# A change to a kernel

A Trainium2 kernel in Tile. Each change is traced through the code before it is run; then its result is given, and at the end why.

## The inputs

From the reference program:

~~~python
D_MODEL = 2048
BATCH = 1
SEQ = 256
DEPTH = 1
FOX_HEADS = 8
FOX_HEAD_DIM = 128
FOX_WIDTH = FOX_HEADS * FOX_HEAD_DIM
NSA_HEADS = 8
NSA_KV_GROUPS = 2
NSA_HPG = NSA_HEADS // NSA_KV_GROUPS
NSA_QK_DIM = 192
NSA_V_DIM = 128
NSA_WIDTH = NSA_HEADS * NSA_V_DIM
CMP_BLOCK = 32
CMP_STRIDE = 16
CMP_HIDDEN = 256
SEL_BLOCK = 64
SEL_TOPK = 16
SEL_LOCAL = 2
FORCE_SCORE = 1.0e4
WINDOW = 512
Q_BLOCK = 128
SEL_Q_CHUNK = 32
KV_K = NSA_KV_GROUPS * NSA_QK_DIM
KV_V = NSA_KV_GROUPS * NSA_V_DIM
D_FF = -(-(8 * D_MODEL) // (3 * 256)) * 256
RMS_EPS = 1e-6
IN_SPLITS = (FOX_WIDTH, FOX_WIDTH, FOX_WIDTH, FOX_HEADS,
             NSA_HEADS * NSA_QK_DIM, KV_K, KV_V, KV_K, KV_V, KV_K, KV_V,
             3 * NSA_HEADS, D_MODEL, D_MODEL)
D_IN = sum(IN_SPLITS)
kernel_name = "hybrid_fox_nsa_gated_parallel_block"
_drawn_inputs = setup_inputs
def setup_inputs(seed: int = 0) -> dict:
    key = jax.random.key(seed)
    ks = jax.random.split(key, 24)
    f32 = jnp.float32
    L = DEPTH
    def nrm(k, shape, fan_in):
        return jax.random.normal(k, shape, f32) * fan_in ** -0.5
    def gain(k, shape):
        return 1.0 + 0.02 * jax.random.normal(k, shape, f32)
    return {
        "x": jax.random.normal(ks[0], (BATCH, SEQ, D_MODEL), f32),
        "norm_attn": gain(ks[1], (L, D_MODEL)),
        "w_in": nrm(ks[2], (L, D_MODEL, D_IN), D_MODEL),
        "fox_f_bias": 3.0 + 0.1 * jax.random.normal(ks[3], (L, FOX_HEADS), f32),
        "fox_q_gain": gain(ks[4], (L, FOX_HEAD_DIM)),
        "fox_k_gain": gain(ks[5], (L, FOX_HEAD_DIM)),
        "nsa_q_gain": gain(ks[6], (L, NSA_QK_DIM)),
        "nsa_kc_gain": gain(ks[7], (L, NSA_QK_DIM)),
        "nsa_ks_gain": gain(ks[8], (L, NSA_QK_DIM)),
        "nsa_kw_gain": gain(ks[9], (L, NSA_QK_DIM)),
        "cmp_pe_k": 0.02 * jax.random.normal(ks[10], (L, CMP_BLOCK, NSA_QK_DIM), f32),
        "cmp_w1_k": nrm(ks[11], (L, CMP_BLOCK * NSA_QK_DIM, CMP_HIDDEN), CMP_BLOCK * NSA_QK_DIM),
        "cmp_w2_k": nrm(ks[12], (L, CMP_HIDDEN, NSA_QK_DIM), CMP_HIDDEN),
        "cmp_pe_v": 0.02 * jax.random.normal(ks[13], (L, CMP_BLOCK, NSA_V_DIM), f32),
        "cmp_w1_v": nrm(ks[14], (L, CMP_BLOCK * NSA_V_DIM, CMP_HIDDEN), CMP_BLOCK * NSA_V_DIM),
        "cmp_w2_v": nrm(ks[15], (L, CMP_HIDDEN, NSA_V_DIM), CMP_HIDDEN),
        "w_up_fox": nrm(ks[16], (L, FOX_WIDTH, D_MODEL), FOX_WIDTH),
        "w_up_nsa": nrm(ks[17], (L, NSA_WIDTH, D_MODEL), NSA_WIDTH),
        "w_out": nrm(ks[18], (L, D_MODEL, D_MODEL), D_MODEL),
        "norm_ffn": gain(ks[19], (L, D_MODEL)),
        "w_ffn_gate": nrm(ks[20], (L, D_MODEL, D_FF), D_MODEL),
        "w_ffn_up": nrm(ks[21], (L, D_MODEL, D_FF), D_MODEL),
        "w_ffn_down": nrm(ks[22], (L, D_FF, D_MODEL), D_FF),
    }
def setup_inputs(seed=0):
    import zlib
    import numpy as np
    out = dict(_drawn_inputs(seed))
    spreads = {}
    factors = {'norm_attn': 6.419,
     'fox_f_bias': 4.567,
     'fox_q_gain': 8.0,
     'fox_k_gain': 8.0,
     'nsa_q_gain': 8.0,
     'nsa_kc_gain': 8.0,
     'nsa_ks_gain': 8.0,
     'nsa_kw_gain': 8.0,
     'cmp_pe_k': 8.0,
     'cmp_pe_v': 43.274,
     'norm_ffn': 4.047}
    for name, (base, spread) in spreads.items():
        noise = np.random.default_rng([zlib.crc32(name.encode()), seed]).standard_normal(out[name].shape)
        drawn = base * np.exp(spread * noise) if base else spread * noise
        out[name] = __import__('jax').numpy.asarray(drawn.astype(out[name].dtype))
    for name, factor in factors.items():
        out[name] = (out[name] * factor).astype(out[name].dtype)
    return out
~~~

## The kernel

This version passes the check below. Parts that the changes do not touch are left out, as marked.

~~~python
from collections import deque
from contextlib import ExitStack
import concourse.bass as bass
import concourse.tile as tile
from concourse import mybir
from concourse.masks import make_identity
from concourse._compat import with_exitstack
F32 = mybir.dt.float32
F32R = mybir.dt.float32r
AF = mybir.ActivationFunctionType
ALU = mybir.AluOpType
AX = mybir.AxisListType
P = 128
D = 2048
KB = D // P
T = 256
NT = T // P
DFF = 5632
EPS = 1e-6
NEG = -1.0e30
FH, FD = 8, 128
NH, DK, DV = 8, 192, 128
NCB, STRIDE, CBLK, CHID = 15, 16, 32, 256
OFF_FQ, OFF_FK, OFF_FV, OFF_FL, OFF_NQ = 0, 1024, 2048, 3072, 3080
OFF_KC, OFF_VC, OFF_KS, OFF_VS, OFF_KW, OFF_VW = 4616, 5000, 5256, 5640, 5896, 6280
OFF_NG, OFF_GA, OFF_GB = 6536, 6560, 8608
RAW_BUFS, SPLIT_BUFS = 6, 5
LOAD_AHEAD, SPLIT_AHEAD = 8, 4
class Chunk:
    def __init__(self, src, nkb, n, mm, pre=None, done=None, need=None):
        self.src, self.nkb, self.n, self.mm = src, nkb, n, mm
        self.pre, self.done, self.need = pre, done, need
        self.raw = self.hi = self.lo = None
class Task:
    def __init__(self, gen):
        self.gen, self.wait, self.over = gen, 0, False
    def step(self):
        try:
            self.wait = next(self.gen) or 1
        except StopIteration:
            self.over = True
@with_exitstack
def hybrid_block(ctx: ExitStack, tc: tile.TileContext, x, norm_attn, w_in, fox_f_bias,
# ... lines 44 to 49 left out
     w_up_fox, w_up_nsa, w_out, norm_ffn, w_ffn_gate, w_ffn_up, w_ffn_down, out) = (
# ... lines 51 to 55 left out
    const = ctx.enter_context(tc.tile_pool(name="const", bufs=1))
    wpool = ctx.enter_context(tc.tile_pool(name="wpool", bufs=1))
    big = ctx.enter_context(tc.tile_pool(name="big", bufs=12))
    work = ctx.enter_context(tc.tile_pool(name="work", bufs=1))
    dram = ctx.enter_context(tc.tile_pool(name="dram", bufs=1, space=bass.MemoryType.DRAM))
    psum = ctx.enter_context(tc.tile_pool(name="psum", bufs=1, space=bass.MemoryType.PSUM))
    ctx.enter_context(tc.manual_schedule())
    uid = [0]
    def nm(s):
        uid[0] += 1
        return f"{s}_{uid[0]}"
    def u8(shape, dt=F32):
        return big.tile(shape, dt, tag="u8", name=nm("u8"), bufs=12)
    def wk(shape, tag, bufs, dt=F32):
        return work.tile(shape, dt, tag=tag, name=nm(tag), bufs=bufs)
    def bank(tag):
        tag = "acc" if tag == "acc" else "m"
        return psum.tile([P, 512], F32, tag=tag, name=nm(tag), bufs=4)
    xin = [u8([P, D]) for _ in range(NT)]
    def load_x(q):
        for t in range(NT):
            nc.sync.dma_start(xin[t][:, q * 512:(q + 1) * 512], x[t * P:(t + 1) * P, q * 512:(q + 1) * 512])
    vna = work.tile([16, P], F32, tag="pt", name="vna", bufs=2)
    nc.scalar.dma_start(vna, norm_attn.rearrange("(k p) -> k p", p=P))
    vec = work.tile([46, P], F32, tag="pt", name="vec", bufs=2)
    nc.vector.memset(vec, 0.0)
    nc.scalar.dma_start(vec[16:32, :], norm_ffn.rearrange("(k p) -> k p", p=P))
    row = lambda a: a.rearrange("(o p) -> o p", o=1)
    nc.scalar.dma_start(vec[32:33, :], row(fox_q_gain))
    nc.scalar.dma_start(vec[33:34, :], row(fox_k_gain))
    for j, g in enumerate((nsa_q_gain, nsa_kc_gain, nsa_ks_gain, nsa_kw_gain)):
        nc.scalar.dma_start(vec[34 + j:35 + j, :], row(g[0:P]))
        nc.scalar.dma_start(vec[38 + j:39 + j, 0:DK - P], row(g[P:DK]))
    pek = work.tile([16, 384], F32, tag="p3", name="pek", bufs=2)
    nc.scalar.dma_start(pek, cmp_pe_k.rearrange("(j i) d -> j (i d)", i=2))
    pev = work.tile([32, P], F32, tag="p3", name="pev", bufs=2)
    nc.scalar.dma_start(pev, cmp_pe_v)
    fbias = const.tile([P, FH], F32, name="fbias")
    nc.scalar.dma_start(fbias, fox_f_bias.partition_broadcast(P))
    ident = const.tile([P, P], F32, name="ident")
    make_identity(nc, ident)
    chunks = []
    tasks = []
    def spawn(gen):
        tk = Task(gen)
        tasks.append(tk)
        return tk
    def finish(tk):
        while not tk.over:
            tk.step()
        if tk in tasks:
            tasks.remove(tk)
    def slot():
        for tk in list(tasks):
            if tk.over:
                continue
            tk.wait -= 1
            if tk.wait <= 0:
                tk.step()
        tasks[:] = [tk for tk in tasks if not tk.over]
    def load(ch):
        ch.raw = wpool.tile([P, 1024], F32, tag="raw", name=nm("raw"), bufs=RAW_BUFS)
        nc.sync.dma_start(ch.raw[:, :ch.nkb * ch.n].rearrange("p (k n) -> p k n", k=ch.nkb),
                          ch.src.rearrange("(k p) n -> p k n", p=P))
    def split(ch):
        m = ch.nkb * ch.n
        hi = wpool.tile([P, 1024], F32R, tag="hi", name=nm("hi"), bufs=SPLIT_BUFS)
        lo = wpool.tile([P, 1024], F32R, tag="lo", name=nm("lo"), bufs=SPLIT_BUFS)
        nc.scalar.activation(hi[:, :m], ch.raw[:, :m], AF.Copy)
        nc.vector.tensor_tensor(lo[:, :m], ch.raw[:, :m], hi[:, :m].bitcast(F32), op=ALU.subtract)
        ch.hi = hi[:, :m].rearrange("p (k n) -> p k n", k=ch.nkb)
        ch.lo = lo[:, :m].rearrange("p (k n) -> p k n", k=ch.nkb)
    def gemm(src, c0, n, nkb, stat, done, need=None, order_last=False):
        accs = []
        res = []
        for kb0 in range(0, nkb, 2):
            first, last = kb0 == 0, kb0 + 2 >= nkb
            def pre(first=first):
                if first:
                    accs.extend(bank("acc") for _ in range(NT))
            def mm(ch, kb0=kb0, first=first, last=last):
                def one(t, j):
                    kb = kb0 + j
                    h, l = stat(kb, t, 0), stat(kb, t, 1)
                    o = accs[t][:, :n]
                    nc.tensor.matmul(o, h, ch.hi[:, j], start=first and j == 0, stop=False)
                    nc.tensor.matmul(o, h, ch.lo[:, j], start=False, stop=False)
                    nc.tensor.matmul(o, l, ch.hi[:, j], start=False, stop=last and j == 1)
                if last:
                    for t in range(NT):
                        for j in range(2):
                            one(t, j)
                else:
                    for j in range(2):
                        for t in range(NT):
                            one(t, j)
            fin = (lambda: done(accs)) if last else None
            nd = (lambda kb0=kb0: need(kb0)) if need else None
            res.append(Chunk(src[kb0 * P:(kb0 + 2) * P, c0:c0 + n], 2, n, mm, pre, fin, nd))
        return res
    vecT = const.tile([P, 46 + 48 + 32], F32, name="vecT")
    VA, VF, VQ, VK, VNA, VNB, VPK, VPV = 0, 16, 32, 33, 34, 38, 46, 94
    base = const.tile([P, 384], F32, name="base")
    maskF = const.tile([P, 384], F32, name="maskF")
    tri = const.tile([P, 256], F32, name="tri")
    slope = [2.0 ** -(h + 1) for h in range(NH)]
    nhalf = const.tile([P, 16], F32, name="nhalf")
    nc.gpsimd.memset(nhalf, -0.5)
    rx = const.tile([P, NT], F32, name="rx")
    rh = const.tile([P, NT], F32, name="rh")
    def constants():
        for o, t, n in ((0, 0, P), (P, 1, T)):
            nc.gpsimd.iota(base[:, o:o + n], pattern=[[1, n]], base=-t * P, channel_multiplier=-1,
                           allow_small_or_imprecise_dtypes=True)
            nc.gpsimd.memset(maskF[:, o:o + n], 0.0)
            for m in (base, maskF):
                nc.gpsimd.affine_select(out=m[:, o:o + n], in_=m[:, o:o + n], pattern=[[-1, n]],
                                        compare_op=ALU.is_ge, fill=NEG, base=t * P, channel_multiplier=1)
        nc.gpsimd.memset(tri, 1.0)
        nc.gpsimd.affine_select(out=tri[:, 0:P], in_=tri[:, 0:P], pattern=[[1, P]],
                                compare_op=ALU.is_ge, fill=0.0, base=0, channel_multiplier=-1)
    tp = bank("tp")
# ... lines 178 to 180 left out
        tp = bank("tp")
# ... lines 182 to 186 left out
    def act_tiles(n):
        return [None] * n
    def stat_of(tiles):
        return lambda kb, t, part: tiles[kb // 4][:, part, kb % 4, t * P:(t + 1) * P]
    def transpose_gain(dst, srcs, q, gcol):
        for half in range(2):
            b = bank("tp")
            for j in range(2):
                for t in range(NT):
                    c = q * 512 + (half * 2 + j) * P
                    nc.tensor.transpose(b[:, (j * 2 + t) * P:(j * 2 + t + 1) * P], srcs[t][:, c:c + P], ident)
            for j in range(2):
                k = half * 2 + j
                g = vecT[:, gcol + q * 4 + k:gcol + q * 4 + k + 1]
                s = b[:, j * 256:(j + 1) * 256]
                nc.scalar.activation(dst[:, 0, k], s, AF.Copy, scale=g)
                nc.vector.scalar_tensor_tensor(dst[:, 1, k], s, g, dst[:, 0, k].bitcast(F32),
                                               op0=ALU.mult, op1=ALU.subtract)
# ... lines 205 to 219 left out
    def row_ssq(dst, src):
        junk = wk([P, 512], "qs", 4)
        nc.scalar.activation(junk[:, :src.shape[-1]], src, AF.Square, accum_out=dst)
    xT = [u8([P, 2, 4, T], F32R) for _ in range(4)]
    def x_norm():
        ss = wk([P, 16], "sm", 12)
        yield 1
        for q in range(4):
            for t in range(NT):
                row_ssq(ss[:, t * 4 + q:t * 4 + q + 1], xin[t][:, q * 512:(q + 1) * 512])
            if q < 3:
                yield 1 if q == 2 else 2
        s2 = wk([P, 16], "sm", 12)
        nc.vector.tensor_reduce(s2[:, :NT], ss[:, :8].rearrange("p (t q) -> p t q", t=NT), axis=AX.X, op=ALU.add)
        rstd_from(rx, s2[:, :NT], D)
        vectors()
        yield 4
        constants()
    spawn(x_norm())
    st = {}
    def head_norm(acc, t, c0, nh, dk, scale):
        ss = wk([P, 16], "sm", 12)
        for j in range(nh):
            junk = wk([P, 512], "qs", 4)
            nc.scalar.activation(junk[:, :dk], acc[:, c0 + j * dk:c0 + (j + 1) * dk], AF.Square,
                                 scale=rx[:, t:t + 1], accum_out=ss[:, j:j + 1])
        r = wk([P, 16], "sm", 12)
        rstd_from(r[:, :nh], ss[:, :nh], dk)
        cf = wk([P, 16], "sm", 12)
        nc.vector.tensor_scalar(cf[:, :nh], r[:, :nh], rx[:, t:t + 1], float(scale), op0=ALU.mult, op1=ALU.mult)
        qs = wk([P, 512], "qs", 4)
        nc.vector.tensor_tensor(qs[:, :nh * dk].rearrange("p (h d) -> p h d", h=nh),
                                acc[:, c0:c0 + nh * dk].rearrange("p (h d) -> p h d", h=nh),
                                cf[:, :nh].unsqueeze(2).to_broadcast([P, nh, dk]), op=ALU.mult)
        return qs
    def fox_qk(accs, dst, h0, scale, gcol):
        qs = [head_norm(accs[t], t, 0, 4, FD, scale) for t in range(NT)]
        yield 2
        for t in range(NT):
            b = bank("tp")
            for j in range(4):
                nc.tensor.transpose(b[:, j * P:(j + 1) * P], qs[t][:, j * P:(j + 1) * P], ident)
            nc.scalar.activation(dst[:, h0:h0 + 4, t * P:(t + 1) * P], b.rearrange("p (h c) -> p h c", h=4),
                                 AF.Copy, scale=vecT[:, gcol:gcol + 1])
            yield 1
    def nsa_qk(accs, c0, nh, scale, gi, dsta, dstb):
        qs = [head_norm(accs[t], t, c0, nh, DK, scale) for t in range(NT)]
        yield 2
        for t in range(NT):
            b = bank("tp")
            for j in range(nh):
                nc.tensor.transpose(b[:, j * P:(j + 1) * P], qs[t][:, j * DK:j * DK + P], ident)
                nc.tensor.transpose(b[:64, (2 + j) * P:(3 + j) * P], qs[t][:, j * DK + P:(j + 1) * DK], ident)
            b3 = b.rearrange("p (h c) -> p h c", h=4)
            nc.scalar.activation(dsta(t), b3[:, :nh], AF.Copy, scale=vecT[:, VNA + gi:VNA + gi + 1])
            nc.vector.tensor_scalar(dstb(t), b3[:64, 2:2 + nh], vecT[:64, VNB + gi:VNB + gi + 1], None, op0=ALU.mult)
            yield 1
    def put(eng, dst, src, t):
        if eng == "a":
            nc.scalar.activation(dst, src, AF.Copy, scale=rx[:, t:t + 1])
        else:
            nc.vector.tensor_scalar(dst, src, rx[:, t:t + 1], None, op0=ALU.mult)
    kTa = const.tile([P, 2, 512], F32, name="kTa")
    kTb = const.tile([64, 2, 512], F32, name="kTb")
    vsw = const.tile([P, NT, 2, 2, DV], F32, name="vsw")
    def kv1(accs):
        tok = st["tok"] = u8([P, NT, 1024])
        for t in range(NT):
            put("a", tok[:, t, 0:512], accs[t], t)
            g3 = accs[t][:, 0:384].rearrange("p (g d) -> p g d", g=2)
            ext = tok[:, t, 640:896].rearrange("p (g d) -> p g d", g=2)
            put("v", ext[:, :, 0:64], g3[:, :, P:DK], t)
            put("v", ext[:, :, 64:P], g3[:, :, 0:64], t)
    def kv2(accs):
        tok = st["tok"]
        for t in range(NT):
            put("v", tok[:, t, 512:640], accs[t][:, 0:P], t)
        spawn(nsa_qk(accs, P, 2, 1.0, 2, lambda t: kTa[:, :, t * P:(t + 1) * P],
                     lambda t: kTb[:, :, t * P:(t + 1) * P]))
        st["xa"] = spawn(build_xa())
    def kv3(accs):
        for t in range(NT):
            put("v", vsw[:, t, 0].rearrange("p g d -> p (g d)"), accs[t][:, 0:256], t)
        spawn(nsa_qk(accs, 256, 1, 1.0, 3, lambda t: kTa[:, 0:1, 256 + t * P:256 + (t + 1) * P],
                     lambda t: kTb[:, 0:1, 256 + t * P:256 + (t + 1) * P]))
    def kv4(accs):
        for t in range(NT):
            put("v", vsw[:, t, 1].rearrange("p g d -> p (g d)"), accs[t][:, DK:DK + 256], t)
        st["gate"] = spawn(nsa_gates([accs[t][:, DK + 256:DK + 280] for t in range(NT)]))
        spawn(nsa_qk(accs, 0, 1, 1.0, 3, lambda t: kTa[:, 1:2, 256 + t * P:256 + (t + 1) * P],
                     lambda t: kTb[:, 1:2, 256 + t * P:256 + (t + 1) * P]))
    gcmp = const.tile([P, NT, NH], F32, name="gcmp")
    gsw = const.tile([P, NH, 4], F32, name="gsw")
    def nsa_gates(srcs):
        e = wk([P, NT, 24], "sg", 2)
        for t in range(NT):
            put("v", e[:, t], srcs[t], t)
        nc.scalar.activation(e, e, AF.Exp, scale=-1.0)
        nc.vector.tensor_scalar(e, e, 1.0, None, op0=ALU.add)
        g = wk([P, NT, 24], "sg", 2)
        nc.vector.reciprocal(g, e)
        g4 = g.rearrange("p t (h c) -> p t h c", c=3)
        nc.vector.tensor_copy(gcmp, g4[:, :, :, 0])
        for j, (t, c) in enumerate(((1, 1), (1, 2), (0, 1), (0, 2))):
            nc.vector.tensor_copy(gsw[:, :, j], g4[:, t, :, c])
        yield 1
    def build_xa():
        tok = st["tok"]
        yield 1
        tT = u8([P, 4, 2, T])
        for y in range(4):
            b = bank("tp")
            for g in range(2):
                for t in range(NT):
                    c = (g * DK, 640 + g * P, g * DK + 64, 384 + g * P)[y]
                    nc.tensor.transpose(b[:, (g * 2 + t) * P:(g * 2 + t + 1) * P], tok[:, t, c:c + P], ident)
            nc.vector.tensor_copy(tT[:, y].rearrange("p g t -> p (g t)"), b)
            yield 1
        xa = st["xa_t"] = []
        for a in range(2):
            raw = wk([P, 8, 3, 30], "p3", 2)
            for g in range(2):
                for y, lo, hi, par in ((0, 0, P, 0), (1, 0, 64, 0), (1, 64, P, 1), (2, 0, P, 1)):
                    src = tT[lo:hi, y, g].rearrange("p (n j i) -> p j n i", j=8, i=2)[:, :, a:a + 15, par]
                    pe = vecT[lo:hi, VPK + 16 * y + 8 * a:VPK + 16 * y + 8 * a + 8]
                    nc.vector.tensor_tensor(raw[lo:hi, :, y, g * 15:(g + 1) * 15], src,
                                            pe.unsqueeze(2).to_broadcast([hi - lo, 8, 15]), op=ALU.add)
            yield 1
            xt = u8([P, 24, 60], F32R)
            r2 = raw.rearrange("p j y n -> p (j y) n")
            nc.scalar.activation(xt[:, :, 0:30], r2, AF.Copy)
            nc.vector.tensor_tensor(xt[:, :, 30:60], r2, xt[:, :, 0:30].bitcast(F32), op=ALU.subtract)
            xa.append(xt)
            yield 1
        xt = u8([P, 32, 60], F32R)
        for a in range(2):
            raw = wk([P, 16, 30], "p3", 2)
            for g in range(2):
                src = tT[:, 3, g].rearrange("p (n i) -> p i n", i=16)[:, :, a:a + 15]
                pe = vecT[:, VPV + 16 * a:VPV + 16 * a + 16]
                nc.vector.tensor_tensor(raw[:, :, g * 15:(g + 1) * 15], src,
                                        pe.unsqueeze(2).to_broadcast([P, 16, 15]), op=ALU.add)
            sl = slice(16 * a, 16 * a + 16)
            nc.scalar.activation(xt[:, sl, 0:30], raw, AF.Copy)
            nc.vector.tensor_tensor(xt[:, sl, 30:60], raw, xt[:, sl, 0:30].bitcast(F32), op=ALU.subtract)
            yield 1
        xa.append(xt)
    cacc = wk([60, 2, CHID], "pt", 2)
    def cmp_chunks():
        res = []
        for which, w1, nkb in ((0, cmp_w1_k, 48), (1, cmp_w1_v, 32)):
            for kb0 in range(0, nkb, 4):
                def mm(ch, which=which, kb0=kb0):
                    xt = st["xa_t"][2] if which else st["xa_t"][kb0 // 24]
                    o = bank("O")[:60, :CHID]
                    for j in range(4):
                        s = xt[:, kb0 + j if which else (kb0 + j) % 24]
                        nc.tensor.matmul(o, s, ch.hi[:, j], start=j == 0, stop=False)
                        nc.tensor.matmul(o, s, ch.lo[:, j], start=False, stop=j == 3)
                    if kb0 == 0:
                        nc.vector.tensor_copy(cacc[:, which], o)
                    else:
                        nc.vector.tensor_tensor(cacc[:, which], o, cacc[:, which], op=ALU.add)
                last = kb0 + 4 == nkb
                fin = (lambda which=which: st.__setitem__(("cmp", which), spawn(cmp_finish(which)))) if last else None
                res.append(Chunk(w1[kb0 * P:(kb0 + 4) * P, :], 4, CHID, mm, None, fin,
                                 lambda: [st["xa"]]))
        return res
    kcTa = const.tile([P, 2, 15], F32, name="kcTa")
    kcTb = const.tile([64, 2, 15], F32, name="kcTb")
    vcg = const.tile([15, 2, DV], F32, name="vcg")
    def cmp_finish(which):
        yield 1
        b = bank("tp")
        for c in range(2):
            nc.tensor.transpose(b[:, c * 60:(c + 1) * 60], cacc[:, which, c * P:(c + 1) * P], ident[:60, :60])
        hs = wk([P, 2, 60], "qs", 4)
        nc.scalar.activation(hs.rearrange("p c n -> p (c n)"), b[:, 0:120], AF.Copy)
        pre = wk([P, 2, 30], "cs", 4)
        nc.vector.tensor_tensor(pre, hs[:, :, 0:30], hs[:, :, 30:60], op=ALU.add)
        e = wk([P, 2, 30], "cs", 4)
        nc.scalar.activation(e, pre, AF.Exp, scale=-1.0)
        nc.vector.tensor_scalar(e, e, 1.0, None, op0=ALU.add)
        rc = wk([P, 2, 30], "cs", 4)
        nc.vector.reciprocal(rc, e)
        hid = wk([P, 2, 30], "cs", 4)
        nc.vector.tensor_tensor(hid, pre, rc, op=ALU.mult)
        w2 = cmp_w2_v if which else cmp_w2_k
        nd = DV if which else DK
        wt = wk([P, 2, DK], "qs", 4)
        nc.scalar.dma_start(wt[:, :, :nd], w2.rearrange("(c p) n -> p c n", p=P))
        yield 2
        if which:
            b = bank("tp")
            for g in range(2):
                for c in range(2):
                    nc.tensor.matmul(b[:15, g * DV:(g + 1) * DV], hid[:, c, g * 15:(g + 1) * 15],
                                     wt[:, c, :DV], start=c == 0, stop=c == 1)
            nc.vector.tensor_copy(vcg.rearrange("p g d -> p (g d)"), b[:15, :2 * DV])
            return
        b = bank("tp")
        for c in range(2):
            nc.tensor.matmul(b[:30, :DK], hid[:, c], wt[:, c], start=c == 0, stop=c == 1)
        ss = wk([P, 16], "sm", 12)
        kn = wk([P, 512], "qs", 4)
# ... lines 425 to 438 left out
    cq = const.tile([P, NT, FH], F32, name="cq")
    def fox_decay(srcs):
# ... lines 441 to 446 left out
        nc.scalar.activation(u, az, AF.Exp, scale=-1.0)
# ... lines 448 to 461 left out
        lf = wk([P, NT, FH], "fd", 8)
        nc.vector.scalar_tensor_tensor(lf, z, 0.0, p, op0=ALU.min, op1=ALU.subtract)
        yield 2
        b = bank("tp")
        nc.tensor.matmul(b[:FH, 0:T], lf[:, 0], tri, start=True, stop=False)
        nc.tensor.matmul(b[:FH, P:T], lf[:, 1], tri[:, 0:P], start=False, stop=True)
        nc.tensor.matmul(b[:, 256:264], tri[:, 0:P], lf[:, 0], start=True, stop=True)
        nc.tensor.matmul(b[:, 264:272], tri[:, P:T], lf[:, 0], start=True, stop=False)
        nc.tensor.matmul(b[:, 264:272], tri[:, 0:P], lf[:, 1], start=False, stop=True)
        nct = wk([FH, T], "qs", 4)
        nc.vector.tensor_scalar(nct, b[:FH, 0:T], -1.0, None, op0=ALU.mult)
        nc.vector.tensor_copy(cq.rearrange("p t h -> p (t h)"), b[:, 256:272])
        cd = dram.tile([FH, T], F32, name="cd")
        nc.scalar.dma_start(cd, nct)
        st["cbc"] = u8([P, FH, T])
        nc.scalar.dma_start(st["cbc"], cd.partition_broadcast(P))
    def softmax_parts(parts, coef):
        n = len(parts)
        mx = wk([P, 4], "mx", 4)
        sm = wk([P, 4], "mx", 4)
        for j, (s, b, o) in enumerate(parts):
            nc.vector.tensor_tensor_reduce(out=o, in0=s, in1=b, scale=-1.0, scalar=3.0e38, op0=ALU.add,
                                           op1=ALU.min, accum_out=mx[:, j:j + 1])
            nc.scalar.activation(o, o, AF.Exp, bias=mx[:, j:j + 1], scale=-1.0, accum_out=sm[:, j:j + 1])
        nc.vector.tensor_scalar(sm[:, :n], sm[:, :n], 1e-30, None, op0=ALU.max)
        rc = wk([P, 4], "mx", 4)
        nc.vector.reciprocal(rc[:, :n], sm[:, :n])
        if coef is not None:
            nc.vector.tensor_tensor(rc[:, :n], rc[:, :n], coef, op=ALU.mult)
        for j, (s, b, o) in enumerate(parts):
            nc.vector.tensor_scalar(o, o, rc[:, j:j + 1], None, op0=ALU.mult)
    def put_oT(dst, h, o):
        nc.scalar.activation(dst[0][:, h], o[:, :T], AF.Copy)
        nc.vector.tensor_tensor(dst[1][:, h], o[:, :T], dst[0][:, h].bitcast(F32), op=ALU.subtract)
    def fox_attention():
        qT, kT, v, cbc = st["fqT"], st["fkT"], st["fv"], st["cbc"]
        oT = st["oTf"] = [u8([P, FH, T], F32R) for _ in range(2)]
        pb, pt = {}, {}
        for s in range(FH + 2):
            h = s - 2
            if h >= 0:
                o = bank("O")
                nc.tensor.matmul(o[:, 0:T], v[:, 0, h * FD:(h + 1) * FD], pt[h][:, 0:T], start=True, stop=False)
                nc.tensor.matmul(o[:, P:T], v[:, 1, h * FD:(h + 1) * FD], pt[h][:, T:384], start=False, stop=True)
                put_oT(oT, h, o)
            h = s - 1
            if 0 <= h < FH:
                b = bank("tp")
                for j in range(3):
                    nc.tensor.transpose(b[:, j * P:(j + 1) * P], pb[h][:, j * P:(j + 1) * P], ident)
                pt[h] = wk([P, 1024], "pt", 2)
                nc.vector.tensor_copy(pt[h][:, 0:384], b[:, 0:384])
            h = s
            if h < FH:
                bf = wk([P, 384], "bias", 1)
                nc.vector.scalar_tensor_tensor(bf[:, 0:P], cbc[:, h, 0:P], cq[:, 0, h:h + 1], maskF[:, 0:P],
                                               op0=ALU.add, op1=ALU.add)
                nc.vector.scalar_tensor_tensor(bf[:, P:384], cbc[:, h], cq[:, 1, h:h + 1], maskF[:, P:384],
                                               op0=ALU.add, op1=ALU.add)
                sc = bank("S")
                nc.tensor.matmul(sc[:, 0:P], qT[:, h, 0:P], kT[:, h, 0:P], start=True, stop=True)
                nc.tensor.matmul(sc[:, P:384], qT[:, h, P:T], kT[:, h, 0:T], start=True, stop=True)
                pb[h] = wk([P, 768], "p3", 2)
                softmax_parts([(sc[:, P:384], bf[:, P:384], pb[h][:, P:384]),
                               (sc[:, 0:P], bf[:, 0:P], pb[h][:, 0:P])], None)
            yield 3
    pc = const.tile([P, NT, NH, NCB], F32, name="pc")
    def nsa_compressed():
        qa, qb = st["nqa"], st["nqb"]
        bc = wk([P, NT, NCB], "bc", 1)
        mk = wk([P, NT, NCB], "bm", 1)
        nc.gpsimd.iota(bc, pattern=[[-P, NT], [STRIDE, NCB]], base=CBLK - 1, channel_multiplier=-1,
                       allow_small_or_imprecise_dtypes=True)
        nc.gpsimd.memset(mk, 1.0)
        nc.gpsimd.affine_select(out=mk, in_=mk, pattern=[[P, NT], [-STRIDE, NCB]], compare_op=ALU.is_ge,
                                fill=0.0, base=-(CBLK - 1), channel_multiplier=1)
        nc.gpsimd.affine_select(out=bc, in_=bc, pattern=[[P, NT], [-STRIDE, NCB]], compare_op=ALU.is_ge,
                                fill=NEG, base=-(CBLK - 1), channel_multiplier=1)
        b = bank("S")
        b4 = b[:, 0:NT * NH * NCB].rearrange("p (t h n) -> p t h n", t=NT, h=NH)
        for t in range(NT):
            for h in range(NH):
                g = h // 4
                nc.tensor.matmul(b4[:, t, h], qa[:, h, t * P:(t + 1) * P], kcTa[:, g], start=True, stop=False)
                nc.tensor.matmul(b4[:, t, h], qb[:, h, t * P:(t + 1) * P], kcTb[:, g], start=False, stop=True)
        for h in range(NH):
            nc.vector.scalar_tensor_tensor(pc[:, :, h], bc, slope[h], b4[:, :, h], op0=ALU.mult, op1=ALU.add)
        yield 1
        mx = wk([P, NT, NH], "fd", 8)
        nc.vector.tensor_reduce(mx, pc, axis=AX.X, op=ALU.max)
        bb = [P, NT, NH, NCB]
        nc.vector.tensor_tensor(pc, pc, mx.unsqueeze(3).to_broadcast(bb), op=ALU.subtract)
        nc.scalar.activation(pc, pc, AF.Exp)
        nc.vector.tensor_tensor(pc, pc, mk.unsqueeze(2).to_broadcast(bb), op=ALU.mult)
        sm = wk([P, NT, NH], "fd", 8)
        nc.vector.tensor_reduce(sm, pc, axis=AX.X, op=ALU.add)
        nc.vector.tensor_scalar(sm, sm, 1e-30, None, op0=ALU.max)
        rc = wk([P, NT, NH], "fd", 8)
        nc.vector.reciprocal(rc, sm)
        nc.vector.tensor_tensor(rc, rc, gcmp, op=ALU.mult)
# ... lines 562 to 567 left out
        pb, pt = {}, {}
# ... lines 569 to 614 left out
    def fox_evac(key, gcol, h0, scale):
        def done(accs):
            if key not in st:
                st[key] = u8([P, FH, T])
            st.setdefault("qk", []).append(spawn(fox_qk(accs, st[key], h0, scale, gcol)))
        return done
    def fv_evac(c0):
        def done(accs):
            if "fv" not in st:
                st["fv"] = u8([P, NT, 1024])
            for t in range(NT):
                put("av"[t], st["fv"][:, t, c0:c0 + 512], accs[t], t)
        return done
    def nq_evac(h0, c0):
        def done(accs):
            if "nqa" not in st:
                st["nqa"] = u8([P, NH, T])
                st["nqb"] = u8([64, NH, T])
            if c0:
                st["decay"] = spawn(fox_decay([accs[t][:, 0:8] for t in range(NT)]))
            st.setdefault("nq", []).append(spawn(nsa_qk(
                accs, c0, 2, DK ** -0.5, 0, lambda t: st["nqa"][:, h0:h0 + 2, t * P:(t + 1) * P],
                lambda t: st["nqb"][:, h0:h0 + 2, t * P:(t + 1) * P])))
        return done
    sx = stat_of(xT)
    def proj(c0, n, done, **kw):
        return gemm(w_in, c0, n, KB, sx, done, **kw)
    def x_part(kb0):
        if kb0 % 4 == 0:
            transpose_gain(xT[kb0 // 4], xin, kb0 // 4, VA)
        return []
    stream = []
    stream += proj(OFF_KC, 512, kv1, need=x_part) + proj(OFF_KC + 512, 512, kv2)
    mid = []
    for i in range(2):
        mid += proj(OFF_FQ + 512 * i, 512, fox_evac("fqT", VQ, 4 * i, FD ** -0.5))
    for i in range(2):
        mid += proj(OFF_FK + 512 * i, 512, fox_evac("fkT", VK, 4 * i, 1.0))
    mid += proj(OFF_FL, 8 + 2 * DK, nq_evac(0, 8))
    for i in range(2):
        mid += proj(OFF_FV + 512 * i, 512, fv_evac(512 * i))
    cq_chunks = deque(cmp_chunks())
    for i, ch in enumerate(mid):
        stream.append(ch)
        if i >= 16 and i % 2 and cq_chunks:
            stream.append(cq_chunks.popleft())
    stream += list(cq_chunks)
    def start_fox(accs_done):
        def done(accs):
            accs_done(accs)
            for tk in st["qk"] + [st["decay"]]:
                finish(tk)
            st["fox"] = spawn(fox_attention())
        return done
    stream[-1].done, prev_done = None, stream[-1].done
    def mid_end():
        if prev_done:
            prev_done()
        for tk in st["qk"] + [st["decay"]]:
            finish(tk)
        st["fox"] = spawn(fox_attention())
    stream[-1].done = mid_end
    stream += proj(OFF_VS, 448, kv3) + proj(OFF_KW + DK, 472, kv4)
    for i in range(1, 4):
        done = nq_evac(2 * i, 0)
        if i == 3:
            def done(accs, f=done):
                f(accs)
                st["nsa_ready"] = True
        stream += proj(OFF_NQ + 384 * i, 384, done)
    ga = []
    def ga_evac(i):
        def done(accs):
            if i == 0:
                ga.extend(u8([P, D]) for _ in range(NT))
                for tk in st["nq"] + [st["gate"], st["cmp", 0], st["cmp", 1], st["fox"]]:
                    finish(tk)
                st["nsa"] = spawn(nsa_attention())
            for t in range(NT):
                put("av"[t], ga[t][:, i * 512:(i + 1) * 512], accs[t], t)
            if i == 3:
                for t in range(NT):
                    nc.scalar.activation(ga[t], ga[t], AF.Sigmoid)
        return done
    for i in range(4):
        stream += proj(OFF_GA + 512 * i, 512, ga_evac(i))
    def up_a_evac(i):
        def done(accs):
            sl = slice(i * 512, (i + 1) * 512)
            for t in range(NT):
                nc.vector.tensor_tensor(ga[t][:, sl], accs[t], ga[t][:, sl], op=ALU.mult)
        return done
    def stat_o(key):
        return lambda kb, t, part: st[key][part][:, kb, t * P:(t + 1) * P]
# ... lines 709 to 713 left out
        def done(accs):
            st["gb"] = []
            for t in range(NT):
                g = wk([P, 512], "qs", 4)
                nc.scalar.activation(g, accs[t], AF.Sigmoid, scale=rx[:, t:t + 1])
                st["gb"].append(g)
        return done
    def merge(i, gb, ms):
        yield 1
        mT[i] = u8([P, 2, 4, T], F32R)
        yield from transpose_plain(mT[i], ms)
    def up_b_evac(i):
        def done(accs):
            ms = []
            for t in range(NT):
                m = st["gb"][t]
                nc.vector.tensor_tensor(m, accs[t], m, op=ALU.mult)
                nc.vector.tensor_tensor(m, m, ga[t][:, i * 512:(i + 1) * 512], op=ALU.add)
                ms.append(m)
            mtask[i] = spawn(merge(i, st["gb"], ms))
        return done
    for i in range(4):
        stream += proj(OFF_GB + 512 * i, 512, gb_evac(i))
        stream += gemm(w_up_nsa, i * 512, 512, 8, stat_o("oTn"), up_b_evac(i),
                       need=lambda kb0: [st["nsa"]])
    hs = []
    hT = [None] * 4
    htask = {}
    hss = const.tile([P, NT, 4], F32, name="hss")
    xre = {}
    def load_xre(i):
        xre[i] = [wk([P, 512], "qs", 4) for _ in range(NT)]
        for t in range(NT):
            nc.scalar.dma_start(xre[i][t], x[t * P:(t + 1) * P, i * 512:(i + 1) * 512])
    def h_tail(i):
        yield 1
        hT[i] = u8([P, 2, 4, T], F32R)
        transpose_gain(hT[i], hs, i, VF)
    def out_evac(i):
        def done(accs):
            if i == 0:
                hs.extend(u8([P, D]) for _ in range(NT))
            sl = slice(i * 512, (i + 1) * 512)
            load_xre(i)
            for t in range(NT):
                nc.vector.tensor_tensor(hs[t][:, sl], accs[t], xre[i][t], op=ALU.add)
                row_ssq(hss[:, t, i:i + 1], hs[t][:, sl])
            if i == 3:
                s2 = wk([P, 16], "sm", 12)
                nc.vector.tensor_reduce(s2[:, :NT], hss, axis=AX.X, op=ALU.add)
                rstd_from(rh, s2[:, :NT], D)
            htask[i] = spawn(h_tail(i))
# ... lines 766 to 772 left out
        def done(accs):
            st["fg"] = []
            for t in range(NT):
                g = wk([P, 512], "qs", 4)
                nc.scalar.activation(g, accs[t], AF.Silu, scale=rh[:, t:t + 1])
                st["fg"].append(g)
        return done
    def hid_tail(f, gs):
        yield 1
        hid[f] = u8([P, 2, 4, T], F32R)
        yield from transpose_plain(hid[f], gs)
    def up_evac(f):
        def done(accs):
            gs = st["fg"]
            for t in range(NT):
                nc.vector.scalar_tensor_tensor(gs[t], accs[t], rh[:, t:t + 1], gs[t], op0=ALU.mult, op1=ALU.mult)
            ftask[f] = spawn(hid_tail(f, gs))
        return done
    def down_evac(i, final):
        def done(accs):
            sl = slice(i * 512, (i + 1) * 512)
            for t in range(NT):
                nc.vector.tensor_tensor(hs[t][:, sl], accs[t], hs[t][:, sl], op=ALU.add)
                if final:
                    nc.sync.dma_start(out[t * P:(t + 1) * P, sl], hs[t][:, sl])
        return done
    sh = stat_of(hT)
    for f0, f1 in ((0, 6), (6, 11)):
        for f in range(f0, f1):
            nd = lambda kb0: [htask[kb0 // 4]]
            stream += gemm(w_ffn_gate, f * 512, 512, KB, sh, gate_evac(f), need=nd)
            stream += gemm(w_ffn_up, f * 512, 512, KB, sh, up_evac(f), need=nd)
        for i in range(4):
            stream += gemm(w_ffn_down[f0 * 512:f1 * 512, :], i * 512, 512, (f1 - f0) * 4,
                           lambda kb, t, part, f0=f0: hid[f0 + kb // 4][:, part, kb % 4, t * P:(t + 1) * P],
                           down_evac(i, f1 == 11), need=lambda kb0, f0=f0: [ftask[f0 + kb0 // 4]])
    nload = nsplit = 0
    for i, ch in enumerate(stream):
        while nload < min(i + LOAD_AHEAD, len(stream)):
            if nload - nsplit >= RAW_BUFS:
                if nsplit <= min(i + SPLIT_AHEAD, len(stream) - 1):
                    split(stream[nsplit])
                    nsplit += 1
                    continue
                break
            if nload < 8 and nload % 2 == 0:
                load_x(nload // 2)
            load(stream[nload])
            nload += 1
        while nsplit <= min(i + SPLIT_AHEAD, len(stream) - 1):
            split(stream[nsplit])
            nsplit += 1
        if ch.need:
            for tk in ch.need():
                finish(tk)
        if ch.pre:
            ch.pre()
        ch.mm(ch)
        if ch.done:
            ch.done()
        ch.raw = ch.hi = ch.lo = None
        slot()
    while tasks:
        slot()
_INS = ["x", "norm_attn", "w_in", "fox_f_bias", "fox_q_gain", "fox_k_gain", "nsa_q_gain", "nsa_kc_gain",
        "nsa_ks_gain", "nsa_kw_gain", "cmp_pe_k", "cmp_w1_k", "cmp_w2_k", "cmp_pe_v", "cmp_w1_v",
        "cmp_w2_v", "w_up_fox", "w_up_nsa", "w_out", "norm_ffn", "w_ffn_gate", "w_ffn_up", "w_ffn_down"]
_OUTS = [((1, 256, 2048), "float32")]
def kernel(**inputs):
# ... lines 842 to 848 left out
    for name in _INS:
        a = _np.ascontiguousarray(inputs[name])
        arrays[f"in_{name}_dram"] = a
        args.append(nc.dram_tensor(f"in_{name}_dram", a.shape, _mybir.dt.from_np(a.dtype), kind="ExternalInput").ap())
    for i, (shape, dtype) in enumerate(_OUTS):
        dt = _mybir.dt.from_np(_np.dtype(dtype))
        args.append(nc.dram_tensor(f"out_{i}_dram", shape, dt, kind="ExternalOutput").ap())
# ... lines 856 to 861 left out
~~~

## The check

Each version is built for the chip and then run in the instruction-level simulator with its race detector on. The run must end, and the outputs must be finite and agree with the reference within bounds. A version can fail by a data race, a semaphore race, a deadlock, NaN or inf, wrong values, a read of memory that it has not written, or a refusal by the build. The simulator fills memory that was never written with NaN and refuses most reads of bytes that still belong to an earlier tile. Tile gives a tile its slot at its first write; tiles of one tag take their slots in the order in which the code first writes them, while other ready work may be reordered; a deadlock over slots is found when the kernel is built.

## Change 1, to the kernel above

~~~diff
--- before.py
+++ after.py
@@ -25,7 +25,7 @@
 OFF_KC, OFF_VC, OFF_KS, OFF_VS, OFF_KW, OFF_VW = 4616, 5000, 5256, 5640, 5896, 6280
 OFF_NG, OFF_GA, OFF_GB = 6536, 6560, 8608
 RAW_BUFS, SPLIT_BUFS = 6, 5
-LOAD_AHEAD, SPLIT_AHEAD = 8, 4
+LOAD_AHEAD, SPLIT_AHEAD = 10, 4
 class Chunk:
     def __init__(self, src, nkb, n, mm, pre=None, done=None, need=None):
         self.src, self.nkb, self.n, self.mm = src, nkb, n, mm
@@ -75,25 +75,28 @@
     def load_x(q):
         for t in range(NT):
             nc.sync.dma_start(xin[t][:, q * 512:(q + 1) * 512], x[t * P:(t + 1) * P, q * 512:(q + 1) * 512])
-    vna = work.tile([16, P], F32, tag="pt", name="vna", bufs=2)
-    nc.scalar.dma_start(vna, norm_attn.rearrange("(k p) -> k p", p=P))
     vec = work.tile([46, P], F32, tag="pt", name="vec", bufs=2)
     nc.vector.memset(vec, 0.0)
-    nc.scalar.dma_start(vec[16:32, :], norm_ffn.rearrange("(k p) -> k p", p=P))
-    row = lambda a: a.rearrange("(o p) -> o p", o=1)
-    nc.scalar.dma_start(vec[32:33, :], row(fox_q_gain))
-    nc.scalar.dma_start(vec[33:34, :], row(fox_k_gain))
-    for j, g in enumerate((nsa_q_gain, nsa_kc_gain, nsa_ks_gain, nsa_kw_gain)):
-        nc.scalar.dma_start(vec[34 + j:35 + j, :], row(g[0:P]))
-        nc.scalar.dma_start(vec[38 + j:39 + j, 0:DK - P], row(g[P:DK]))
     pek = work.tile([16, 384], F32, tag="p3", name="pek", bufs=2)
-    nc.scalar.dma_start(pek, cmp_pe_k.rearrange("(j i) d -> j (i d)", i=2))
     pev = work.tile([32, P], F32, tag="p3", name="pev", bufs=2)
-    nc.scalar.dma_start(pev, cmp_pe_v)
     fbias = const.tile([P, FH], F32, name="fbias")
-    nc.scalar.dma_start(fbias, fox_f_bias.partition_broadcast(P))
+    def load_vectors():
+        nc.sync.dma_start(vec[16:32, :], norm_ffn.rearrange("(k p) -> k p", p=P))
+        row = lambda a: a.rearrange("(o p) -> o p", o=1)
+        nc.sync.dma_start(vec[32:33, :], row(fox_q_gain))
+        nc.sync.dma_start(vec[33:34, :], row(fox_k_gain))
+        for j, g in enumerate((nsa_q_gain, nsa_kc_gain, nsa_ks_gain, nsa_kw_gain)):
+            nc.sync.dma_start(vec[34 + j:35 + j, :], row(g[0:P]))
+            nc.sync.dma_start(vec[38 + j:39 + j, 0:DK - P], row(g[P:DK]))
+        nc.sync.dma_start(pek, cmp_pe_k.rearrange("(j i) d -> j (i d)", i=2))
+        nc.sync.dma_start(pev, cmp_pe_v)
+        nc.sync.dma_start(fbias, fox_f_bias.partition_broadcast(P))
+    vna = work.tile([16, P], F32, tag="pt", name="vna", bufs=2)
+    nc.sync.dma_start(vna, norm_attn.rearrange("(k p) -> k p", p=P))
     ident = const.tile([P, P], F32, name="ident")
     make_identity(nc, ident)
+    warm = wk([P, 16], "sm", 12)
+    nc.scalar.activation(warm[:, 0:1], ident[:, 0:1], AF.Exp)
     chunks = []
     tasks = []
     def spawn(gen):
@@ -236,7 +239,7 @@
         yield 4
         constants()
     spawn(x_norm())
-    st = {}
+    st = {"xa_t": [None] * 3}
     def head_norm(acc, t, c0, nh, dk, scale):
         ss = wk([P, 16], "sm", 12)
         for j in range(nh):
@@ -254,7 +257,7 @@
         return qs
     def fox_qk(accs, dst, h0, scale, gcol):
         qs = [head_norm(accs[t], t, 0, 4, FD, scale) for t in range(NT)]
-        yield 2
+        yield 3
         for t in range(NT):
             b = bank("tp")
             for j in range(4):
@@ -264,7 +267,7 @@
             yield 1
     def nsa_qk(accs, c0, nh, scale, gi, dsta, dstb):
         qs = [head_norm(accs[t], t, c0, nh, DK, scale) for t in range(NT)]
-        yield 2
+        yield 3
         for t in range(NT):
             b = bank("tp")
             for j in range(nh):
@@ -290,13 +293,14 @@
             ext = tok[:, t, 640:896].rearrange("p (g d) -> p g d", g=2)
             put("v", ext[:, :, 0:64], g3[:, :, P:DK], t)
             put("v", ext[:, :, 64:P], g3[:, :, 0:64], t)
+        st["xa", 0] = spawn(build_xa_k())
     def kv2(accs):
         tok = st["tok"]
         for t in range(NT):
             put("v", tok[:, t, 512:640], accs[t][:, 0:P], t)
         spawn(nsa_qk(accs, P, 2, 1.0, 2, lambda t: kTa[:, :, t * P:(t + 1) * P],
                      lambda t: kTb[:, :, t * P:(t + 1) * P]))
-        st["xa"] = spawn(build_xa())
+        st["xa", 1] = spawn(build_xa_v())
     def kv3(accs):
         for t in range(NT):
             put("v", vsw[:, t, 0].rearrange("p g d -> p (g d)"), accs[t][:, 0:256], t)
@@ -323,19 +327,21 @@
         for j, (t, c) in enumerate(((1, 1), (1, 2), (0, 1), (0, 2))):
             nc.vector.tensor_copy(gsw[:, :, j], g4[:, t, :, c])
         yield 1
-    def build_xa():
-        tok = st["tok"]
-        yield 1
-        tT = u8([P, 4, 2, T])
-        for y in range(4):
-            b = bank("tp")
-            for g in range(2):
-                for t in range(NT):
-                    c = (g * DK, 640 + g * P, g * DK + 64, 384 + g * P)[y]
-                    nc.tensor.transpose(b[:, (g * 2 + t) * P:(g * 2 + t + 1) * P], tok[:, t, c:c + P], ident)
-            nc.vector.tensor_copy(tT[:, y].rearrange("p g t -> p (g t)"), b)
+    def tok_transpose(y):
+        tok, tT = st["tok"], st["tT"]
+        b = bank("tp")
+        for g in range(2):
+            for t in range(NT):
+                c = (g * DK, 640 + g * P, g * DK + 64, 384 + g * P)[y]
+                nc.tensor.transpose(b[:, (g * 2 + t) * P:(g * 2 + t + 1) * P], tok[:, t, c:c + P], ident)
+        nc.vector.tensor_copy(tT[:, y].rearrange("p g t -> p (g t)"), b)
+    def build_xa_k():
+        yield 1
+        tT = st["tT"] = u8([P, 4, 2, T])
+        for y in range(3):
+            tok_transpose(y)
             yield 1
-        xa = st["xa_t"] = []
+        xa = st["xa_t"]
         for a in range(2):
             raw = wk([P, 8, 3, 30], "p3", 2)
             for g in range(2):
@@ -349,8 +355,13 @@
             r2 = raw.rearrange("p j y n -> p (j y) n")
             nc.scalar.activation(xt[:, :, 0:30], r2, AF.Copy)
             nc.vector.tensor_tensor(xt[:, :, 30:60], r2, xt[:, :, 0:30].bitcast(F32), op=ALU.subtract)
-            xa.append(xt)
+            xa[a] = xt
             yield 1
+    def build_xa_v():
+        yield 1
+        tT = st["tT"]
+        tok_transpose(3)
+        yield 1
         xt = u8([P, 32, 60], F32R)
         for a in range(2):
             raw = wk([P, 16, 30], "p3", 2)
@@ -363,7 +374,7 @@
             nc.scalar.activation(xt[:, sl, 0:30], raw, AF.Copy)
             nc.vector.tensor_tensor(xt[:, sl, 30:60], raw, xt[:, sl, 0:30].bitcast(F32), op=ALU.subtract)
             yield 1
-        xa.append(xt)
+        st["xa_t"][2] = xt
     cacc = wk([60, 2, CHID], "pt", 2)
     def cmp_chunks():
         res = []
@@ -383,7 +394,7 @@
                 last = kb0 + 4 == nkb
                 fin = (lambda which=which: st.__setitem__(("cmp", which), spawn(cmp_finish(which)))) if last else None
                 res.append(Chunk(w1[kb0 * P:(kb0 + 4) * P, :], 4, CHID, mm, None, fin,
-                                 lambda: [st["xa"]]))
+                                 lambda which=which: [st["xa", which]]))
         return res
     kcTa = const.tile([P, 2, 15], F32, name="kcTa")
     kcTb = const.tile([64, 2, 15], F32, name="kcTb")
@@ -407,7 +418,7 @@
         w2 = cmp_w2_v if which else cmp_w2_k
         nd = DV if which else DK
         wt = wk([P, 2, DK], "qs", 4)
-        nc.scalar.dma_start(wt[:, :, :nd], w2.rearrange("(c p) n -> p c n", p=P))
+        nc.gpsimd.dma_start(wt[:, :, :nd], w2.rearrange("(c p) n -> p c n", p=P))
         yield 2
         if which:
             b = bank("tp")
@@ -472,9 +483,9 @@
         nc.vector.tensor_scalar(nct, b[:FH, 0:T], -1.0, None, op0=ALU.mult)
         nc.vector.tensor_copy(cq.rearrange("p t h -> p (t h)"), b[:, 256:272])
         cd = dram.tile([FH, T], F32, name="cd")
-        nc.scalar.dma_start(cd, nct)
+        nc.gpsimd.dma_start(cd, nct)
         st["cbc"] = u8([P, FH, T])
-        nc.scalar.dma_start(st["cbc"], cd.partition_broadcast(P))
+        nc.gpsimd.dma_start(st["cbc"], cd.partition_broadcast(P))
     def softmax_parts(parts, coef):
         n = len(parts)
         mx = wk([P, 4], "mx", 4)
@@ -539,11 +550,13 @@
                                 fill=NEG, base=-(CBLK - 1), channel_multiplier=1)
         b = bank("S")
         b4 = b[:, 0:NT * NH * NCB].rearrange("p (t h n) -> p t h n", t=NT, h=NH)
-        for t in range(NT):
-            for h in range(NH):
-                g = h // 4
+        for h in range(NH):
+            g = h // 4
+            for t in range(NT):
                 nc.tensor.matmul(b4[:, t, h], qa[:, h, t * P:(t + 1) * P], kcTa[:, g], start=True, stop=False)
                 nc.tensor.matmul(b4[:, t, h], qb[:, h, t * P:(t + 1) * P], kcTb[:, g], start=False, stop=True)
+            if h % 2:
+                yield 1
         for h in range(NH):
             nc.vector.scalar_tensor_tensor(pc[:, :, h], bc, slope[h], b4[:, :, h], op0=ALU.mult, op1=ALU.add)
         yield 1
@@ -639,49 +652,33 @@
     sx = stat_of(xT)
     def proj(c0, n, done, **kw):
         return gemm(w_in, c0, n, KB, sx, done, **kw)
-    def x_part(kb0):
-        if kb0 % 4 == 0:
-            transpose_gain(xT[kb0 // 4], xin, kb0 // 4, VA)
-        return []
     stream = []
-    stream += proj(OFF_KC, 512, kv1, need=x_part) + proj(OFF_KC + 512, 512, kv2)
+    stream += proj(OFF_KC, 512, kv1) + proj(OFF_KC + 512, 512, kv2)
     mid = []
     for i in range(2):
         mid += proj(OFF_FQ + 512 * i, 512, fox_evac("fqT", VQ, 4 * i, FD ** -0.5))
     for i in range(2):
         mid += proj(OFF_FK + 512 * i, 512, fox_evac("fkT", VK, 4 * i, 1.0))
     mid += proj(OFF_FL, 8 + 2 * DK, nq_evac(0, 8))
-    for i in range(2):
-        mid += proj(OFF_FV + 512 * i, 512, fv_evac(512 * i))
-    cq_chunks = deque(cmp_chunks())
-    for i, ch in enumerate(mid):
-        stream.append(ch)
-        if i >= 16 and i % 2 and cq_chunks:
-            stream.append(cq_chunks.popleft())
-    stream += list(cq_chunks)
-    def start_fox(accs_done):
-        def done(accs):
-            accs_done(accs)
+    tail = proj(OFF_VS, 448, kv3) + proj(OFF_KW + DK, 472, kv4)
+    for i in range(1, 4):
+        tail += proj(OFF_NQ + 384 * i, 384, nq_evac(2 * i, 0))
+    def start_fox(fv_done):
+        def done(accs):
+            fv_done(accs)
             for tk in st["qk"] + [st["decay"]]:
                 finish(tk)
             st["fox"] = spawn(fox_attention())
         return done
-    stream[-1].done, prev_done = None, stream[-1].done
-    def mid_end():
-        if prev_done:
-            prev_done()
-        for tk in st["qk"] + [st["decay"]]:
-            finish(tk)
-        st["fox"] = spawn(fox_attention())
-    stream[-1].done = mid_end
-    stream += proj(OFF_VS, 448, kv3) + proj(OFF_KW + DK, 472, kv4)
-    for i in range(1, 4):
-        done = nq_evac(2 * i, 0)
-        if i == 3:
-            def done(accs, f=done):
-                f(accs)
-                st["nsa_ready"] = True
-        stream += proj(OFF_NQ + 384 * i, 384, done)
+    mid += proj(OFF_FV, 512, fv_evac(0)) + proj(OFF_FV + 512, 512, start_fox(fv_evac(512)))
+    cmps = cmp_chunks()
+    first = 5
+    for i, ch in enumerate(mid):
+        while cmps and i > first + (len(mid) - 1 - first) * (20 - len(cmps)) / 20:
+            stream.append(cmps.pop(0))
+        stream.append(ch)
+    assert not cmps
+    stream += tail
     ga = []
     def ga_evac(i):
         def done(accs):
@@ -744,7 +741,7 @@
     def load_xre(i):
         xre[i] = [wk([P, 512], "qs", 4) for _ in range(NT)]
         for t in range(NT):
-            nc.scalar.dma_start(xre[i][t], x[t * P:(t + 1) * P, i * 512:(i + 1) * 512])
+            nc.gpsimd.dma_start(xre[i][t], x[t * P:(t + 1) * P, i * 512:(i + 1) * 512])
     def h_tail(i):
         yield 1
         hT[i] = u8([P, 2, 4, T], F32R)
@@ -807,21 +804,29 @@
                            lambda kb, t, part, f0=f0: hid[f0 + kb // 4][:, part, kb % 4, t * P:(t + 1) * P],
                            down_evac(i, f1 == 11), need=lambda kb0, f0=f0: [ftask[f0 + kb0 // 4]])
     nload = nsplit = 0
+    def split_ahead(i):
+        return min(i + SPLIT_AHEAD if i >= 8 else i + 1, len(stream) - 1)
+    def split_next():
+        nonlocal nsplit
+        if nsplit < 8 and nsplit % 2 == 0:
+            transpose_gain(xT[nsplit // 2], xin, nsplit // 2, VA)
+        split(stream[nsplit])
+        nsplit += 1
     for i, ch in enumerate(stream):
         while nload < min(i + LOAD_AHEAD, len(stream)):
             if nload - nsplit >= RAW_BUFS:
-                if nsplit <= min(i + SPLIT_AHEAD, len(stream) - 1):
-                    split(stream[nsplit])
-                    nsplit += 1
+                if nsplit <= split_ahead(i):
+                    split_next()
                     continue
                 break
             if nload < 8 and nload % 2 == 0:
                 load_x(nload // 2)
             load(stream[nload])
             nload += 1
-        while nsplit <= min(i + SPLIT_AHEAD, len(stream) - 1):
-            split(stream[nsplit])
-            nsplit += 1
+            if nload == 8:
+                load_vectors()
+        while nsplit <= split_ahead(i):
+            split_next()
         if ch.need:
             for tk in ch.need():
                 finish(tk)
@@ -831,7 +836,8 @@
         if ch.done:
             ch.done()
         ch.raw = ch.hi = ch.lo = None
-        slot()
+        if ch.nkb == 2:
+            slot()
     while tasks:
         slot()
 _INS = ["x", "norm_attn", "w_in", "fox_f_bias", "fox_q_gain", "fox_k_gain", "nsa_q_gain", "nsa_kc_gain",
~~~

### Trace

1. The diff, hunk by hunk.
- `LOAD_AHEAD` 8 to 10: tag `raw`, 6 slots.
- Setup: `vec` is first written before `vna` (tag `pt`, 2). The small loads move to `nc.sync` in `load_vectors`. `warm` (tag `sm`) gets an Exp.
- `st` starts with `xa_t` of three. `fox_qk` and `nsa_qk` yield 3, holding `qs` tiles (4 slots).
- `build_xa` becomes `build_xa_k`, spawned in `kv1`, and `build_xa_v`, spawned in `kv2`. They share `tT` and `tok`.
- `cmp_chunks` needs `st["xa", which]`. The w2, `cd`, `cbc` and `xre` DMAs go to gpsimd.
- `nsa_compressed`: h outer, t inner, a yield after each odd h. Its bank `b` (tag `m`, 4) lives across these.
- Stream: `x_part` is gone, compression chunks are spread over `mid`, and `start_fox` wraps the last FV. `nsa_ready` is gone.
- Driver: `split_ahead`, `split_next` with `transpose_gain`, `load_vectors` at nload 8, and `slot()` only for nkb 2.

2. Does each xT tile exist before its matmul? At i=0, loads 0 to 5 run. Then 6-0>=6 and 0<=1 give `split_next`: `transpose_gain(xT[0])`, split 0. Load 6, split 1, load 7, nload=8, `load_vectors()`. Next, 8-2=6 and 2<=1 is false: break. At i=1, `split_ahead` is 2, so nsplit 2 writes xT[1] before chunk 2 (kb 4) reads it. nsplit 4 falls at i=3 and nsplit 6 at i=5, ahead of chunks 4 and 6. xin quarter q was loaded at nload=2q, always at or before nsplit=2q. Closed.

3. Is the gain column ready? `transpose_gain` reads vecT columns 0 to 15. In the old code chunk 0's `need` read them before any `slot()`, hence before `vectors()` ran, so the setup at `tp = bank("tp")` (lines 178 to 180 left out) had to fill them. `vna` now arrives by a sync DMA written before that point. Closed by position.

4. Is `vec` loaded before `vectors()`? `x_norm` steps after chunks 0, 1, 3, 5, 6 and calls `vectors()` after chunk 6. `load_vectors()` is emitted at i=0, exactly once, since nload passes 8 once. pek, pev and fbias share that point. The vector-engine memset of `vec` precedes its DMAs; Tile orders the overlap. rx is written after chunk 6 and `kv1` reads it after chunk 7.

5. Can the startup queues block each other? Sync's load 6 waits for the release of raw 0 by split 0. Split 0 on ScalarE and VectorE stands behind `transpose_gain`, which needs xin quarter 0, ident and vna, all issued earlier on sync or gpsimd. Nothing waits on a later sync item.

6. Slots of `raw`, `hi` and `lo`. At i=7 splits reach 8; at i=8 they reach 12. Live then are 8 to 12, five, equal to SPLIT_BUFS; chunk 7's readers are already emitted. A middle trip: nsplit becomes i+5 and nload i+10, five raw tiles. At the end both limits clamp to len(stream)-1. The guard `nload - nsplit >= RAW_BUFS` holds raw at 6.

7. Are the `build_xa_k` reads of `tok` written? y=0 reads g*192 to g*192+128, y=2 reads g*192+64 to +192 (max 384), y=1 reads 640 to 896. `kv1` writes 0:512 and 640:896. Only y=3 reads 384 to 640, and it is in `build_xa_v`, spawned after `kv2` writes 512:640. The k task runs after chunks 7 (yield), 8, 9, 10 (transposes), 11 to 14 (raw, xt0, raw, xt1). `st["tT"]` is set at 8; the v task reads it at 16. VPK columns date from chunk 6. The v task ends at 19. The p3 raw tiles follow pek and pev, which `vectors()` has consumed.

8. Stream placement. len(mid)=4*8+8+16=56. Compression chunk k goes before the first i > 5+2.5k: k=0 at i=6, k=11 (last k-side) at i=33, k=19 at i=53. All are popped, so `assert not cmps` holds. `need` finishes tasks spawned long before, so no key is missing.

9. `slot()` skips nkb 4. Could deferred readers of `acc` banks now run too late? Every projection's last chunk has nkb 2, so the `slot()` right after `done` starts its task, and `head_norm` reads both accs in that step. The next pair uses the other two banks of four. fox_decay's first lines are partly left out; it also starts in that slot.

10. `qs` pressure with yield 3. fox_qk holds two tiles at i=7-11, 15-19, 23-27, 31-35; nsa_qk at 39-43. cmp_finish(0) steps at 33, then 34, when the older fk task has already released its t=0 tile: live are one tile, hs, then wt. At 36 the fk tiles are gone. cmp_finish(1) steps at 53, 54, 56, where no head_norm pair is held. At 39-43 the pair plus `nct` makes three. The first nsa_qk of the tail starts at 63. No point seen needs a fifth; the left-out lines of cmp_finish are not judged.

11. `u8`, 12 slots. Early: xin 2, xT 4, tok, tT, xt0, xt1 make 10. At i=47: xT 4, xt2, fqT, fkT, nqa, nqb, cbc, fv make 11. In fox, xt2 is dead (its last reader precedes i=53) and oTf adds two: 12, exact. ga is first written after `finish(st["fox"])` freed fqT, fkT, cbc and fv. Closed.

12. `pt`: vec and vna are released by setup and `vectors()`. cacc is first written at i=6 and last transposed at slot 54; fox's first pt tile comes after 55. Both slots are obtainable.

13. `nsa_compressed`. Columns (t*8+h)*15 run to 240, one bank. Each (t,h) pair is start then stop, back to back; the Trainium skill's PSUM page says a start clears only bits, not data, in the bank, so finished groups keep their sums. Yields fall after complete pairs, and others take different banks: `b` is one of four, and other tasks printed read their bank within one step. The VectorE reads follow h=7. nsa_attention's left-out lines are not judged.

14. DMA moves. The gpsimd transfers are fp32 to fp32 between SBUF and DRAM, which the skill's DMA page gives to the software generator. `cd` is written then read on gpsimd; queue order would not suffice, but `cd` is a pool tile, so Tile places the completion wait. `xre`, `wt` are pool tiles too.

15. Names. `start_fox(fv_evac(512))` writes fv, then finishes qk and decay, all spawned by i=39. `row` is now local and `nsa_ready` gone; no printed line reads either outside. `warm` reads ident after `make_identity` and is never read.

16. Weighing. No fault follows from the printed lines. The riskiest new access is build_xa_k's read of `tok` before `kv2`; it is closed by the column list `(g * DK, 640 + g * P, g * DK + 64, 384 + g * P)[y]` with `range(3)`. Next is the exact fit of 12 `u8` slots, closed by k=19 landing at i=53. The forecast is that the version passes.

Verdict before the run: it passes the check (chance of passing: 88 in 100).

### Result

The version passed the check.

## Why change 1 passed

A near version deadlocked:

~~~text
DeadlockException: Deadlock detected!
Tile u8_495_2269 (needed by I-2458, InstTensorTensor from kernel.py::498) is waiting for a slot of tag 'u8' of pool 'big' (bufs=12); all of that tag's slots are held by u8_150_825, u8_175_883, u8_263_1288, u8_376_1753, u8_377_1754, u8_417_1899, u8_443_2037, u8_494_2268, u8_5_101, u8_6_102, u8_7_103, u8_8_104.
Tile raw_550_2501 (needed by I-2502, InstDMACopy from kernel.py::121) is waiting for a slot of tag 'raw' of pool 'wpool' (bufs=6); all of that tag's slots are held by raw_514_2342, raw_525_2384, raw_528_2402, raw_531_2420, raw_535_2436, raw_547_2483.
[cut]
~~~

From that version to this one (the hunks that bear on the fault; 8 others are left out):

~~~diff
--- before.py
+++ after.py
@@ -665,9 +672,12 @@
         return done
     mid += proj(OFF_FV, 512, fv_evac(0)) + proj(OFF_FV + 512, 512, start_fox(fv_evac(512)))
-    cmps = deque(cmp_chunks())
-    for i, ch in enumerate(mid + tail):
+    cmps = cmp_chunks()
+    first = 5
+    for i, ch in enumerate(mid):
+        while cmps and i > first + (len(mid) - 1 - first) * (20 - len(cmps)) / 20:
+            stream.append(cmps.pop(0))
         stream.append(ch)
-        if i >= 12 and i % 3 == 0 and cmps:
-            stream.append(cmps.popleft())
+    assert not cmps
+    stream += tail
     ga = []
     def ga_evac(i):
~~~

The tightest place is tag `u8`, 12 slots in the code. When fox attention first writes its second `oTf` tile, the live tiles are four `xT`, `fqT`, `fkT`, `nqa`, `nqb`, `cbc`, `fv` and two `oTf`: exactly 12. That fits only if the value side's `xt` is already released.

This version guarantees it with `while cmps and i > first + (len(mid) - 1 - first) * (20 - len(cmps)) / 20` and `assert not cmps`. The twentieth compression chunk goes in before `mid` index 53, and `start_fox` acts at index 55.

The near version walked `mid + tail` with `i >= 12 and i % 3 == 0`, so its twentieth chunk came after index 69. Fox starts at 55 and writes `oTf` at its third step, index 61, with three value chunks (after 63, 66, 69) still to read `xt`. That makes 13 tiles. The message fits: twelve holders, among them `u8_494_2268`, while `u8_495_2269` waits for an `InstTensorTensor`, likely the second write of `put_oT`. Which holder is `xt` is likely `u8_150_825` or `u8_175_883`. The waiting `raw` load is likely a consequence. That a slot is taken at first write comes from the statement of the check; that it is freed only after all the tile's accessors is how Tile releases a tile. The build found the deadlock, so no program existed.

The trace in hindsight. The forecast was right. Step 11 decided it, with step 8's placement: 11 tiles at index 47, `xt2` gone before fox, two `oTf` added, 12. Recounted, both hold, and the near run confirms that a thirteenth tile deadlocks.

Step 6 is false in a detail: "both limits clamp to len(stream)-1". The load limit is `min(i + LOAD_AHEAD, len(stream))`; only the split limit clamps to `len(stream) - 1`. The slot counts stand.

Step 3 rested on the left-out setup lines; steps 9, 10 and 13 partly on left-out lines of `fox_decay`, `cmp_finish` and `nsa_attention`. The pass settles these for the simulator. It settles nothing about the chip.

To carry over. When interleaved chunks are moved relative to a task that allocates from the same tag, find the last reader of each long-lived tile in emission order and count the live tiles at the task's first writes against the tag's slots.
